# A change to a kernel

A Trainium2 kernel in raw Bass. Each change is traced through the code before it is run; then its result is given, and at the end why.

## The inputs

From the reference program:

~~~python
D_MODEL = 1024
BATCH = 1
SEQ = 2048
DEPTH = 1
CTX_LEN = 256
GRID_W = 64
CONV_WIDTH = 512
HGRN_WIDTH = 512
MIX_WIDTH = CONV_WIDTH + HGRN_WIDTH
HGRN_HEAD_DIM = 128
HGRN_HEADS = HGRN_WIDTH // HGRN_HEAD_DIM
CONV_K = 31
CONV_PAD = (CONV_K - 1) // 2
CHUNK = 64
N_EXPERTS = 16
EXPERT_FF = D_MODEL
CAPACITY_FACTOR = 2
N_MOD = 6
EPS = 1e-6
OFF_CONV_A = 0
OFF_CONV_B = OFF_CONV_A + CONV_WIDTH
OFF_Q = OFF_CONV_B + CONV_WIDTH
OFF_I = OFF_Q + HGRN_WIDTH
OFF_FF = OFF_I + HGRN_WIDTH
OFF_FB = OFF_FF + HGRN_WIDTH
OFF_G = OFF_FB + HGRN_WIDTH
IN_COLS = OFF_G + HGRN_WIDTH
kernel_name = 'hymba_conformer_hgrn2_ecmoe_dit'
_drawn_inputs = setup_inputs
def setup_inputs(seed: int = 0) -> dict:
    key = jax.random.key(seed)
    ks = jax.random.split(key, 21)
    f32 = jnp.float32
    def nrm(k, shape, scale):
        return jax.random.normal(k, shape, f32) * scale
    return {
        'x': nrm(ks[0], (BATCH, SEQ, D_MODEL), 1.0),
        'c': nrm(ks[1], (BATCH, D_MODEL), 1.0),
        'ctx': nrm(ks[2], (BATCH, CTX_LEN, D_MODEL), 1.0),
        'c_ctx': nrm(ks[3], (D_MODEL,), 1.0),
        'ada_w': nrm(ks[4], (DEPTH, D_MODEL, N_MOD * D_MODEL), D_MODEL ** -0.5),
        'ada_b': nrm(ks[5], (DEPTH, N_MOD * D_MODEL), 0.02),
        'norm1_g': 1.0 + nrm(ks[6], (DEPTH, D_MODEL), 0.02),
        'w_in': nrm(ks[7], (DEPTH, D_MODEL, IN_COLS), D_MODEL ** -0.5),
        'conv_taps': nrm(ks[8], (DEPTH, CONV_K, CONV_WIDTH), CONV_K ** -0.5),
        'conv_bias': nrm(ks[9], (DEPTH, CONV_WIDTH), 0.02),
        'conv_ln_g': 1.0 + nrm(ks[10], (DEPTH, CONV_WIDTH), 0.02),
        'conv_ln_b': nrm(ks[11], (DEPTH, CONV_WIDTH), 0.02),
        'hgrn_lb_logits': nrm(ks[12], (DEPTH + 1, 2, HGRN_WIDTH), 0.5),
        'hgrn_norm_g': 1.0 + nrm(ks[13], (DEPTH, HGRN_WIDTH), 0.02),
        'w_out': nrm(ks[14], (DEPTH, MIX_WIDTH, D_MODEL), MIX_WIDTH ** -0.5),
        'norm2_g': 1.0 + nrm(ks[15], (DEPTH, D_MODEL), 0.02),
        'router_w': nrm(ks[16], (DEPTH, D_MODEL, N_EXPERTS), D_MODEL ** -0.5),
        'w_gate': nrm(ks[17], (DEPTH, N_EXPERTS, D_MODEL, EXPERT_FF), D_MODEL ** -0.5),
        'w_up': nrm(ks[18], (DEPTH, N_EXPERTS, D_MODEL, EXPERT_FF), D_MODEL ** -0.5),
        'w_down': nrm(ks[19], (DEPTH, N_EXPERTS, EXPERT_FF, D_MODEL), EXPERT_FF ** -0.5),
        'final_g': 1.0 + nrm(ks[20], (D_MODEL,), 0.02),
    }
def setup_inputs(seed=0):
    import zlib
    import numpy as np
    out = dict(_drawn_inputs(seed))
    spreads = {}
    factors = {'ctx': 6.908,
     'c_ctx': 5.569,
     'norm1_g': 2.703,
     'conv_bias': 16.882,
     'conv_ln_g': 34.736,
     'conv_ln_b': 38.463,
     'hgrn_norm_g': 13.742,
     'final_g': 8.747,
     'norm2_g': 8.0}
    for name, (base, spread) in spreads.items():
        noise = np.random.default_rng([zlib.crc32(name.encode()), seed]).standard_normal(out[name].shape)
        drawn = base * np.exp(spread * noise) if base else spread * noise
        out[name] = __import__('jax').numpy.asarray(drawn.astype(out[name].dtype))
    for name, factor in factors.items():
        out[name] = (out[name] * factor).astype(out[name].dtype)
    return out
~~~

## The kernel

This version passes the check below. Parts that the changes do not touch are left out, as marked.

~~~python
from contextlib import ExitStack
import concourse.bass as bass
from concourse import mybir
F32 = mybir.dt.float32
BF16 = mybir.dt.bfloat16
I32 = mybir.dt.int32
U32 = mybir.dt.uint32
ACT = mybir.ActivationFunctionType
ALU = mybir.AluOpType
AX = mybir.AxisListType
P = 128
D = 1024
KD = D // P
T = 2048
TC = 256
NT = T // P
SEG = 512
NSEG = T // SEG
CW = 512
NCT = CW // P
HEADS = 4
# ... lines 22 to 32 left out
class Mem:
    def __init__(self, nc, ctx):
        self.nc, self.ctx = nc, ctx
    def sb(self, name, shape, dt=F32):
        return self.ctx.enter_context(self.nc.sbuf_tensor(name, shape, dt))
    def ps(self, name, shape, dt=F32):
        return self.ctx.enter_context(self.nc.psum_tensor(name, shape, dt))
    def sem(self, name):
        return self.nc.alloc_semaphore(name)
    def sems(self, name, n):
        return [self.sem(f"{name}{i}") for i in range(n)]
def wait(engine, sem, value):
    if not (isinstance(value, int) and value <= 0):
        engine.wait_ge(sem, value)
def peeled(engine, n, one):
    one(0)
    with engine.Fori(1, n) as i:
        one(i)
def triple(nc, out, pairs):
    n = len(pairs)
    for k, (lh, ll, rh, rl) in enumerate(pairs):
        nc.tensor.matmul(out, lh, rh, start=(k == 0), stop=False)
# ... lines 55 to 132 stand in the diff
                nc.scalar.activation(cth[:], cc[:], ACT.Tanh, scale=0.5).then_inc(c_th, 1)
# ... lines 134 to 190 stand in the diff
                                          pt[q][:].rearrange("p (a s j) -> p a s j", a=4, s=2)[:, :, :, 0])\
                        .then_inc(modc_sb, 1)
                dve.wait_ge(modc_sb, 4)
                dve.wait_ge(col_in, 16)
                nc.vector.scalar_tensor_tensor(A1[:], modc[:, KD:2 * KD, :], 1.0,
# ... lines 196 to 245 stand in the diff
                        j = 4 * q + a
                        last = nc.tensor.transpose(pt[q][:, a * P:(a + 1) * P], modrow[:, j * P:(j + 1) * P], K["ident"][:])
                    last.then_inc(modc_ps, 1)
                tiles = 0
                for g, (t0, n) in enumerate(groups):
                    tiles += n
                    pe.wait_ge(xn_ok, tiles)
                    for k in range(KD):
# ... lines 254 to 281 stand in the diff
        th = m.sb("th", [P, 2, SEG])
        u = m.sb("u", [P, 2, T])
        co = m.sb("co", [P, NCT, T])
# ... lines 285 to 294 stand in the diff
        pb = [m.ps(f"pb{i}", [P, SEG]) for i in range(2)]
        pmu, pva = pa, pb
# ... lines 297 to 319 stand in the diff
                        sp.wait_ge(ml_ok, q + 1)
                        for part, buf in ((0, mh), (1, ml)):
                            dst = scr["mixed"][4 * n:4 * n + 4, :, part, c, :]
                            sp.dma_start(dst.rearrange("t p j -> p t j"),
# ... lines 324 to 327 left out
            def _(pool):
                with nc.allow_non_contiguous_dma(reason="per-channel constants into columns"):
                    for c in range(NCT):
                        pool.dma_start(taps[:, c, :], I["conv_taps"][0, :, c * P:(c + 1) * P].rearrange("k p -> p k"))\
                            .then_inc(par_in, 16)
# ... lines 333 to 350 stand in the diff
                    act.wait_ge(w_in[s % 4], 16 * (s // 4 + 1))
                    if 8 <= s < 12:
                        act.wait_ge(ab_ps, NSEG * ((s - 8) // 2 + 1))
# ... lines 354 to 366 stand in the diff
                    for n in range(NSEG):
                        q = c * NSEG + n
                        act.wait_ge(ab_ps, q + 1)
                        if q >= 2:
                            act.wait_ge(u_ok, q - 1)
# ... lines 372 to 386 stand in the diff
                        act.wait_ge(xc_ok, q + 1)
                        if q >= 2:
                            act.wait_ge(va_ps, q - 1)
                        nc.scalar.activation(sq[:, q % 2], co[:, c, n * SEG:(n + 1) * SEG], ACT.Square).then_inc(sq_ok, 1)
                        if c == 1 and n >= 1:
                            job(ln_job(n - 1, 4))
# ... lines 393 to 404 left out
                    for c in range(NCT):
# ... lines 406 to 413 left out
                        nc.scalar.activation(tl[:, q % 2], y[:, q % 2], ACT.Tanh).then_inc(t_ok, 1)
                        if c >= 1:
                            cast(q - 1)
                    cast(n * NCT + NCT - 1)
                    job(ln_job(n, 2))
                    job(ln_job(n, 3))
# ... lines 420 to 425 stand in the diff
                    dve.wait_ge(w_hi, s + 1)
                    w = SLAB[s][1]
                    nc.vector.tensor_tensor(wlo[:, w], wst[:, s % 4], whi[:, w], ALU.subtract).then_inc(w_lo, 1)
                for s in range(4):
                    w_split(s)
                dve.wait_ge(par_in, 16 * (NCT + 3))
# ... lines 432 to 482 left out
                for n in range(NSEG):
# ... lines 484 to 503 left out
                    low(n * NCT + NCT - 1)
            @block.tensor
            def _(pe):
# ... lines 507 to 523 stand in the diff
                    last.then_inc(job_ps, 1)
                for c in range(NCT):
                    pe.wait_ge(w_lo, (2, 4, 10, 12)[c])
                    for n in range(NSEG):
# ... lines 528 to 530 left out
                        t0 = TC + n * SEG
                        for s, bank in ((2 * c % 4, pa), (2 * c % 4 + 1, pb)):
                            last = triple(nc, bank[q % 2][:], [
# ... lines 534 to 541 stand in the diff
                def mean(n):
                    if n >= 2:
                        pe.wait_ge(xc_ok, NCT * (n - 1))
                    for c in range(NCT):
                        last = nc.tensor.matmul(pmu[n % 2][:], K["mean_cw"][:], co[:, c, n * SEG:(n + 1) * SEG],
                                                start=(c == 0), stop=(c == NCT - 1))
# ... lines 548 to 573 left out
    READ = [2, 1, 3, 0]
# ... lines 575 to 601 left out
    first, seen = [], set()
    for d, s in UNITS:
        first.append(s not in seen)
# ... lines 605 to 607 left out
        wst = m.sb("hwst", [P, 2, KD, P])
# ... lines 609 to 623 left out
        S = m.sb("S", [P, 2, ST + 1, P])
# ... lines 625 to 644 left out
        pj, pk, pat, pm = m.ps("pj", [P, SEG]), m.ps("pk", [P, SEG]), m.ps("pat", [P, SEG]), m.ps("hpm", [P, SEG])
        hpar_in, lb_ok, msk_ok, zero_ok = m.sem("hpar_in"), m.sem("lb_ok"), m.sem("msk_ok"), m.sem("zero_ok")
        hd_ok, pf_ok, ng_ok = m.sem("hd_ok"), m.sem("pf_ok"), m.sem("ng_ok")
        w_in, w_hi, w_lo = m.sems("hw_in", 2), m.sem("hw_hi"), m.sem("hw_lo")
# ... lines 649 to 660 left out
        wv = I["w_in"][0].rearrange("(k p) n -> p k n", p=P)
# ... lines 662 to 696 left out
                def load(h):
                    wait(sp, u_ps, U(h, 2 - NU))
                    hv = scr["v"][bass.ds(h, 1)].rearrange("h p t d -> p (h t) d")
                    hq = scr["q"][bass.ds(h, 1)].rearrange("h p t -> p (h t)")
                    sp.dma_start(v[:, 0:TC // P, :], hv[:, 0:TC // P, :]).then_inc(vc_in, 16)
                    start = isinstance(h, int) and h == 0
                    for n, s in enumerate((0, 3, 1, 2) if start else READ):
                        if not start and s:
                            wait(sp, qh_ok, h * NX - 3 + n)
                            sp.dma_start(qT[:, s * SEG:(s + 1) * SEG], hq[:, s * SEG:(s + 1) * SEG]).then_inc(q_in[s], 16)
                        t0 = TC // P + s * (SEG // P)
                        if not start:
                            wait(sp, o_ps, h * NX - 3 + n)
                        sp.dma_start(v[:, t0:t0 + SEG // P, :], hv[:, t0:t0 + SEG // P, :]).then_inc(v_in[s], 16)
                        if start or not s:
                            sp.dma_start(qT[:, s * SEG:(s + 1) * SEG], hq[:, s * SEG:(s + 1) * SEG]).then_inc(q_in[s], 16)
# ... lines 713 to 778 left out
                def normed(r, j):
                    wait(pool, rs_ok, r * NSEG + j + 1)
                    nc.gpsimd.tensor_tensor(of[:, j], of[:, j], rsb[:, j % 2], ALU.mult).then_inc(y_ok, 1)
# ... lines 782 to 1080 left out
                        last = nc.tensor.transpose(pk[:, t * P:(t + 1) * P], KK[:, p, t * P:(t + 1) * P], K["ident"][:])
# ... lines 1082 to 1160 left out
def outproj_stage(nc, K, I, scr):
    with nc.cleanup_on_exit(), ExitStack() as ctx:
        m = Mem(nc, ctx)
        wst = m.sb("owst", [P, 2, KD, SEG])
        whi = m.sb("owhi", [P, KD, D], BF16)
# ... lines 1166 to 1171 stand in the diff
        x1 = m.sb("x1", [P, 2, D])
        junk = m.sb("ojunk", [P, D])
        st = m.sb("st", [P, 2, 4])
        h2 = m.sb("h2", [P, 2, D])
        row32 = m.sb("row", [P, 2, ROWW], I32)
        row = row32[:].bitcast(BF16)
        prob = row32[:, :, D:ROWW].bitcast(F32)
        h2T = m.sb("h2T", [P, D])
# ... lines 1180 to 1183 left out
        ptp = m.ps("ptp", [P, 2, SEG])
# ... lines 1185 to 1190 stand in the diff
            m.sems("ors", 2), m.sems("ohn", 2), m.sems("oh2", 2))
        hi_ok, lo_ok, tp_ps, tp_ok, lg_ps, mx_ok, ex_ok, ri_ok, pr_ok, pt_ps, pt_ok = (
            m.sems("ohi", 2), m.sems("olo", 2), m.sems("otp", 2), m.sems("otc", 2), m.sems("olg", 2), m.sems("omx", 2),
            m.sems("oex", 2), m.sems("ori", 2), m.sems("opr", 2), m.sems("oppt", 2), m.sems("optc", 2))
        x1_out, row_out = m.sems("x1_out", 2), m.sems("orow_out", 2)
        pT_out = m.sem("pT_out")
        wv = I["w_out"][0].rearrange("(k p) n -> p k n", p=P)
# ... lines 1198 to 1210 left out
        with nc.Block() as block:
            @block.sync
            def _(sp):
# ... lines 1214 to 1217 left out
                for w in range(4):
                    c, ks = piece(w)
                    sp.dma_start(wst[:, c, ks], wv[:, ks, c * SEG:(c + 1) * SEG]).then_inc(w_in[w], 16)
                    if w == 1:
# ... lines 1222 to 1227 stand in the diff
                def load_x(t, p, n):
                    wait(sp, x1_ok[p], n)
                    sp.dma_start(xt[:, p], tile_rows(I["x"][0], t)).then_inc(x_in[p], 16)
                def store_x1(t, p, n):
                    wait(sp, x1_ok[p], n + 1)
                    sp.dma_start(tile_rows(scr["y"], t), x1[:, p]).then_inc(x1_out[p], 16)
# ... lines 1234 to 1236 left out
                    sp.dma_start(tile_rows(scr["rows"], t), row32[:, p]).then_inc(row_out[p], 16)
# ... lines 1238 to 1257 left out
                sp.dma_start(scr["pT"], pT[:]).then_inc(pT_out, 16)
                for s in range(2):
                    wait(sp, x1_out[s], 16 * NT // 2)
                    wait(sp, row_out[s], 16 * NT // 2)
# ... lines 1262 to 1268 stand in the diff
                    wait(pool, x1_out[p], n * 16)
                    wait(pool, hn_ok[p], n)
                    nc.gpsimd.tensor_tensor(x1[:, p], xt[:, p], t1[:, p], ALU.add).then_inc(x1_ok[p], 1)
                    wait(pool, hn_ok[p], n + 1)
                    nc.gpsimd.tensor_tensor(h2[:, p], h2[:, p], mrow[:, 2], ALU.add).then_inc(h2_ok[p], 1)
                steps(pool, lambda t, p, n, have: front(t, p, n) if have[0] else None)
            @block.scalar
            def _(act):
                for w in range(4):
                    c, ks = piece(w)
                    wait(act, w_in[w], 16)
                    nc.scalar.activation(whi[:, ks, c * SEG:(c + 1) * SEG], wst[:, c, ks], ACT.Copy).then_inc(w_hi, 1)
                def front(t, p, n):
# ... lines 1282 to 1306 left out
            def _(dve):
                for w in range(4):
                    c, ks = piece(w)
# ... lines 1310 to 1316 stand in the diff
                    nc.vector.tensor_tensor(t1[:, p], pout[p][:].rearrange("p a j -> p (a j)"), mrow[:, 0], ALU.mult)\
                        .then_inc(t1_ok[p], 1)
                def front(t, p, n):
                    wait(dve, sd_ok[p], n + 1)
                    nc.vector.reciprocal(st[:, p, 2:3], st[:, p, 1:2]).then_inc(rs_ok[p], 1)
# ... lines 1322 to 1350 left out
            def _(pe):
                def project(p, n, c):
# ... lines 1353 to 1357 left out
                    last = triple(nc, pout[p][:, c, :], [
# ... lines 1359 to 1362 left out
                def turn(p, n):
                    wait(pe, h2_ok[p], n + 1)
                    wait(pe, tp_ok[1 - p], n + p)
                    for k in range(KD):
                        last = nc.tensor.transpose(ptp[:, k // 4, (k % 4) * P:(k % 4 + 1) * P], h2[:, p, k * P:(k + 1) * P],
                                                   K["ident"][:])
# ... lines 1369 to 1375 stand in the diff
                        last = nc.tensor.matmul(plg, h2T[:, k * P:(k + 1) * P], rw[:, k, :], start=(k == 0),
                                                stop=(k == KD - 1))
                    last.then_inc(lg_ps[p], 1)
# ... lines 1379 to 1381 left out
                    nc.tensor.transpose(ppt, prob[:, p, :], K["ident"][:]).then_inc(pt_ps[p], 1)
# ... lines 1383 to 1401 left out
    def __init__(self, m, I):
        self.mats = [I["w_gate"], I["w_up"], I["w_gate"], I["w_up"], I["w_down"], I["w_down"]]
        self.st = m.sb("mwst", [P, self.NS, KD, self.FH])
        self.hi = m.sb("mwhi", [P, self.NB, KD, self.FH], BF16)
        self.lo = m.sb("mwlo", [P, self.NB, KD, self.FH], BF16)
        self.loaded, self.hi_ok, self.lo_ok = m.sems("mw_in", self.NS), m.sem("mw_hi"), m.sems("mw_lo", self.NS)
    def load(self, sp, e, b):
        src = self.mats[b][0, bass.ds(e, 1), :, :].rearrange("e (k p) n -> p (e k) n", p=P)
        c = self.HALF_OF[b] * self.FH
        sp.dma_start(self.st[:, b % self.NS], src[:, :, c:c + self.FH]).then_inc(self.loaded[b % self.NS], 16)
# ... lines 1412 to 1428 left out
        before = m.sb("before", [P, P])
# ... lines 1430 to 1555 left out
                    last = nc.tensor.transpose(ptr[:, half, :], slot[:, half * P:(half + 1) * P], K["ident"][:])
# ... lines 1557 to 1559 left out
    wst, whi, wlo, w_in, w_hi, w_lo = EW.st, EW.hi, EW.lo, EW.loaded, EW.hi_ok, EW.lo_ok
# ... lines 1561 to 1563 left out
        rows = rows32[:].bitcast(BF16)
# ... lines 1565 to 1604 left out
        late = whi[:, 0:2].rearrange("p b k n -> p (b k n)").bitcast(F32)
        junk = wlo[:, 0:2].rearrange("p b k n -> p (b k n)").bitcast(F32)
# ... lines 1607 to 1609 left out
        def experts(engine, prep, body, last=None):
# ... lines 1611 to 1935 left out
def build(nc, I, out, debug=False):
    kind = "ExternalOutput" if debug else "Internal"
    scr = {
        "modrows": nc.dram_tensor("s_modrows", [8, SEG], F32, kind=kind).ap(),
        "q": nc.dram_tensor("s_q", [HEADS, P, T], F32, kind=kind).ap(),
        "g": nc.dram_tensor("s_g", [HEADS, P, T], F32, kind=kind).ap(),
        "v": nc.dram_tensor("s_v", [HEADS, P, TC // P + NT, P], F32, kind=kind).ap(),
        "mixed": nc.dram_tensor("s_mixed", [NT, P, 2, KD, P], BF16, kind=kind).ap(),
        "rows": nc.dram_tensor("s_rows", [T, ROWW], I32, kind=kind).ap(),
        "pT": nc.dram_tensor("s_pT", [NE, T], F32, kind=kind).ap(),
        "y": nc.dram_tensor("s_y", [T, D], F32, kind=kind).ap(),
    }
    with ExitStack() as whole:
        m = Mem(nc, whole)
        K = {"ident": m.sb("ident", [P, P]), "identb": m.sb("identb", [P, P], BF16), "ones": m.sb("ones", [P, P]),
             "mean_cw": m.sb("mean_cw", [P, P]), "mean_p": m.sb("mean_p", [P, P]), "eps": m.sb("eps", [P, 1]),
             "const_ok": m.sem("const_ok"), "n_const": 8}
        with nc.Block() as block:
            @block.gpsimd
            def _(pool):
# ... lines 1956 to 1959 left out
                for t in ("ident", "identb"):
                    nc.gpsimd.affine_select(out=K[t][:], in_=K[t][:], compare_op=ALU.not_equal, fill=1.0, base=0,
                                            pattern=[[-1, P]], channel_multiplier=1).then_inc(K["const_ok"], 1)
        with ExitStack() as mixer:
# ... lines 1964 to 1971 stand in the diff
        K["R"] = m.sb("R", [P, NE, NT, 4], BF16)
        with nc.cleanup_on_exit(), ExitStack() as experts:
            EW = ExpertWeights(Mem(nc, experts), I)
            topk_stage(nc, K, I, scr, EW)
            moe_stage(nc, K, I, scr, EW, out)
# ... lines 1977 to 1994 left out
~~~

## The check

Each version is built for the chip and then run in the instruction-level simulator with its race detector on. The run must end, and the outputs must be finite and agree with the reference within bounds. A version can fail by a data race, a semaphore race, a deadlock, NaN or inf, wrong values, a read of memory that it has not written, or a refusal by the build. The simulator fills memory that was never written with NaN and refuses most reads of bytes that still belong to an earlier tile.

## Change 1, to the kernel above

~~~diff
--- before.py
+++ after.py
@@ -55,78 +55,78 @@
         nc.tensor.matmul(out, lh, rl, start=False, stop=False)
         last = nc.tensor.matmul(out, ll, rh, start=False, stop=(k == n - 1))
     return last
-def modulate_stage(nc, K, I, scr):
-    NCH = 12
+def modulate_stage(nc, K, I, scr, CW_):
+    NCH = 4
     groups = [(0, 2)] + [(2 + 4 * s, 4) for s in range(NSEG)]
+    NQ = len(groups) * KD
     with nc.cleanup_on_exit(), ExitStack() as ctx:
         m = Mem(nc, ctx)
         cc = m.sb("cc", [P, 2, KD])
         cth = m.sb("cth", [P, 2, KD])
-        csil = m.sb("csil", [P, 2, KD])
-        crep = m.sb("crep", [P, KD, P])
         cmix = m.sb("cmix", [P, KD, P])
-        ada = m.sb("ada", [P, 2, KD, SEG])
-        adab = m.sb("adab", [1, 2, SEG])
+        big = m.sb("big", [P, NCH, KD, SEG])
+        xc = m.sb("xc", [P, 2, D])
+        x1 = m.sb("xg1", [P, 4, D])
         modrow = m.sb("modrow", [P, 2 * D])
+        adab = modrow[0:1].rearrange("p (n e) -> p n e", e=SEG)
         modc = m.sb("modc", [P, 2 * KD, 2])
         n1c = m.sb("n1c", [P, KD])
         A1 = m.sb("A1", [P, KD, 2])
-        n2r = m.sb("n2r", [P, D])
-        rows = m.sb("rows", [P, 2, SEG])
-        xb = m.sb("xb", [P, 2, 4, D])
-        junk = m.sb("junk", [P, D])
+        junk = m.sb("junk", [P, D], BF16)
         ss = m.sb("ss", [P, 5, 4])
         rstd = m.sb("rstd", [P, 5, 4])
-        hf = m.sb("hf", [P, 2, SEG])
+        hf = m.sb("hf", [P, 4, SEG])
         pm = [m.ps(f"pm{i}", [P, SEG]) for i in range(2)]
         pt = [m.ps(f"pt{i}", [P, SEG]) for i in range(4)]
-        c_in, col_in, n2_in = m.sem("c_in"), m.sem("col_in"), m.sem("n2_in")
-        ada_in, x_in = m.sems("ada_in", 2), m.sems("x_in", 2)
-        c_th, c_sil, c_rep = m.sem("c_th"), m.sem("c_sil"), m.sem("c_rep")
+        csil = K["csil"]
+        c_in, col_in, adab_in, ada_in, x_in = (m.sem("c_in"), m.sem("col_in"), m.sem("adab_in"), m.sems("ada_in", NCH),
+                                               m.sems("x_in", len(groups)))
+        c_th, c_sil, c_mix = m.sem("c_th"), m.sem("c_sil"), m.sem("c_mix")
         mod_ps, mod_sb, modc_ps, modc_sb = m.sem("mod_ps"), m.sem("mod_sb"), m.sem("modc_ps"), m.sem("modc_sb")
-        row_out = m.sems("row_out", 2)
         a1_ok, ss_ok, std_ok, rstd_ok, xn_ok = m.sem("a1_ok"), m.sem("ss_ok"), m.sem("std_ok"), m.sem("rstd_ok"), m.sem("xn_ok")
-        tp_ps, hi_ok, hf_ok, lo_ok = m.sem("tp_ps"), m.sem("hi_ok"), m.sem("hf_ok"), m.sem("lo_ok")
+        tp_ps, hi_ok, hf_ok, lod_ok, lop_ok = (m.sem("tp_ps"), m.sem("hi_ok"), m.sem("hf_ok"), m.sem("lod_ok"),
+                                               m.sem("lop_ok"))
         ada_v = I["ada_w"][0].rearrange("(p k) e -> p k e", k=KD)
-        def chunks_with(g):
-            return [] if g == 0 else [2 + 2 * g, 3 + 2 * g]
+        def rows_of(g):
+            if g < 2:
+                return (xc, x1)[g][:]
+            return big[:, g - 2].rearrange("p k e -> p (k e)").rearrange("p (n d) -> p n d", d=D)
+        def on_dve(q):
+            return q % 4 == 3
+        def pool_los(q):
+            return 3 * (q // 4) + min(3, q % 4 + 1)
+        def lo(engine, q):
+            g, k = divmod(q, KD)
+            t0, n = groups[g]
+            engine.tensor_tensor(K["hlo"][:, k, t0 * P:(t0 + n) * P], hf[:, q % 4, 0:n * P],
+                                 K["hhi"][:, k, t0 * P:(t0 + n) * P], ALU.subtract)\
+                .then_inc(lod_ok if on_dve(q) else lop_ok, 1)
         with nc.Block() as block:
             @block.sync
             def _(sp):
                 sp.dma_start(cc[:, 0, :], I["c"].rearrange("a (p k) -> (a p) k", k=KD)).then_inc(c_in, 16)
                 sp.dma_start(cc[:, 1, :], I["c_ctx"].rearrange("(p k) -> p k", k=KD)).then_inc(c_in, 16)
-                def load_ada(n):
-                    if n >= 2:
-                        sp.wait_ge(mod_ps, n - 1)
-                    sp.dma_start(ada[:, n % 2], ada_v[:, :, n * SEG:(n + 1) * SEG]).then_inc(ada_in[n % 2], 16)
-                    sp.dma_start(adab[:, n % 2], I["ada_b"][:, n * SEG:(n + 1) * SEG]).then_inc(ada_in[n % 2], 16)
-                def load_x(g):
-                    t0, n = groups[g]
+                for n in range(NCH):
+                    sp.dma_start(big[:, n], ada_v[:, :, n * SEG:(n + 1) * SEG]).then_inc(ada_in[n], 16)
+                    if n == 0:
+                        sp.dma_start(adab, I["ada_b"][:, 0:NCH * SEG].rearrange("a (n e) -> a n e", e=SEG))\
+                            .then_inc(adab_in, 16)
+                for g, (t0, n) in enumerate(groups):
                     src = I["ctx"][0] if g == 0 else I["x"][0, (t0 - 2) * P:(t0 - 2 + n) * P, :]
                     if g >= 2:
-                        sp.wait_ge(tp_ps, KD * (g - 1))
-                    sp.dma_start(xb[:, g % 2, 0:n, :], src.rearrange("(n p) d -> p n d", p=P)).then_inc(x_in[g % 2], 16)
-                load_ada(0)
-                load_ada(1)
-                load_x(0)
-                load_x(1)
-                load_ada(2)
-                load_ada(3)
-                for g in range(1, 5):
-                    for n in chunks_with(g):
-                        load_ada(n)
-                    if g + 1 < 5:
-                        load_x(g + 1)
+                        sp.wait_ge(mod_ps, g - 1)
+                    sp.dma_start(rows_of(g), src.rearrange("(n p) d -> p n d", p=P)).then_inc(x_in[g], 16)
+                for s in range(4):
+                    CW_.load(sp, s)
             @block.gpsimd
             def _(pool):
                 with nc.allow_non_contiguous_dma(reason="1024 single norm weights into columns"):
                     pool.dma_start(n1c[:], I["norm1_g"][0].rearrange("(k p) -> p k", p=P)).then_inc(col_in, 16)
-                pool.dma_start(n2r[:], I["norm2_g"][0].partition_broadcast(P)).then_inc(n2_in, 16)
-                for n in range(4, NCH):
-                    pool.wait_ge(mod_sb, n + 1)
-                    pool.dma_start(scr["modrows"][n - 4:n - 3, :], rows[0:1, n % 2, :]).then_inc(row_out[n % 2], 16)
-                for s in range(2):
-                    pool.wait_ge(row_out[s], 16 * (NCH - 4) // 2)
+                for q in range(NQ):
+                    if not on_dve(q):
+                        pool.wait_ge(hi_ok, q + 1)
+                        pool.wait_ge(hf_ok, q + 1)
+                        lo(nc.gpsimd, q)
             @block.scalar
             def _(act):
                 act.wait_ge(c_in, 32)
@@ -134,57 +134,55 @@
                 def square(g, j):
                     t0, n = groups[g]
                     if j == 0:
-                        act.wait_ge(x_in[g % 2], 16 * (g // 2 + 1))
+                        act.wait_ge(x_in[g], 16)
                     if t0 + j:
                         act.wait_ge(ss_ok, t0 + j)
-                    nc.scalar.activation(junk[:], xb[:, g % 2, j, :], ACT.Square, accum_out=ss[:, g, j:j + 1])\
+                    nc.scalar.activation(junk[:], rows_of(g)[:, j, :], ACT.Square, accum_out=ss[:, g, j:j + 1])\
                         .then_inc(ss_ok, 1)
                     if j == n - 1:
                         act.wait_ge(ss_ok, t0 + n)
                         act.wait_ge(K["const_ok"], K["n_const"])
                         nc.scalar.activation(ss[:, g, 0:n], ss[:, g, 0:n], ACT.Sqrt, bias=K["eps"][:, 0:1],
                                              scale=1.0 / D).then_inc(std_ok, 1)
-                for j in range(groups[0][1]):
-                    square(0, j)
+                for g in range(2):
+                    for j in range(groups[g][1]):
+                        square(g, j)
+                act.wait_ge(a1_ok, 1)
                 for g, (t0, n) in enumerate(groups):
-                    if g == 0:
-                        act.wait_ge(a1_ok, 1)
                     s = 0 if g else 1
                     for k in range(KD):
                         q = g * KD + k
                         act.wait_ge(tp_ps, q + 1)
                         nc.scalar.activation(K["hhi"][:, k, t0 * P:(t0 + n) * P], pt[q % 4][:, 0:n * P], ACT.Identity,
                                              bias=modc[:, k, s:s + 1], scale=A1[:, k, s:s + 1]).then_inc(hi_ok, 1)
-                        if k < 4 and g + 1 < len(groups):
+                        if k < 4 and 1 <= g < len(groups) - 1:
                             square(g + 1, k)
             @block.vector
             def _(dve):
                 dve.wait_ge(c_th, 1)
                 nc.vector.scalar_tensor_tensor(csil[:], cth[:], 1.0, cc[:], ALU.add, ALU.mult).then_inc(c_sil, 1)
                 dve.wait_ge(c_sil, 1)
-                nc.vector.tensor_scalar(crep[:], csil[:, 0, :].unsqueeze(2).broadcast_to([P, KD, P]), 0.5, None,
-                                        ALU.mult).then_inc(c_rep, 1)
                 for s in range(2):
                     nc.vector.tensor_scalar(cmix[:, :, 64 * s:64 * s + 64],
                                             csil[:, s, :].unsqueeze(2).broadcast_to([P, KD, 64]), 0.5, None,
-                                            ALU.mult).then_inc(c_rep, 1)
+                                            ALU.mult).then_inc(c_mix, 1)
                 def mod_out(n):
                     dve.wait_ge(mod_ps, n + 1)
-                    src = pm[n % 2][:]
-                    if n < 4:
-                        ins = nc.vector.tensor_copy(modrow[:, n * SEG:(n + 1) * SEG], src)
-                    else:
-                        if n >= 6:
-                            dve.wait_ge(row_out[n % 2], 16 * ((n - 4) // 2))
-                        if n in (8, 9):
-                            dve.wait_ge(n2_in, 16)
-                            ins = nc.vector.scalar_tensor_tensor(rows[:, n % 2, :], src, 1.0,
-                                                                 n2r[:, (n - 8) * SEG:(n - 7) * SEG], ALU.add, ALU.mult)
-                        else:
-                            ins = nc.vector.tensor_copy(rows[:, n % 2, :], src)
-                    ins.then_inc(mod_sb, 1)
-                for n in range(4):
+                    nc.vector.tensor_copy(modrow[:, n * SEG:(n + 1) * SEG], pm[n % 2][:]).then_inc(mod_sb, 1)
+                def inverse(g):
+                    n = groups[g][1]
+                    dve.wait_ge(std_ok, g + 1)
+                    nc.vector.reciprocal(rstd[:, g, 0:n], ss[:, g, 0:n]).then_inc(rstd_ok, 1)
+                    dve.wait_ge(rstd_ok, g + 1)
+                def normed(g, j):
+                    row = rows_of(g)[:, j, :]
+                    nc.vector.tensor_scalar(row, row, rstd[:, g, j:j + 1], None, ALU.mult).then_inc(xn_ok, 1)
+                for n in range(NCH - 1):
                     mod_out(n)
+                inverse(0)
+                for j in range(groups[0][1]):
+                    normed(0, j)
+                mod_out(NCH - 1)
                 for q in range(4):
                     dve.wait_ge(modc_ps, q + 1)
                     nc.vector.tensor_copy(modc[:, 4 * q:4 * q + 4, :],
@@ -196,50 +194,42 @@
                                                n1c[:].unsqueeze(2).broadcast_to([P, KD, 2]), ALU.add, ALU.mult)\
                     .then_inc(a1_ok, 1)
                 dve.wait_ge(a1_ok, 1)
-                def inverse(g):
-                    n = groups[g][1]
-                    dve.wait_ge(std_ok, g + 1)
-                    nc.vector.reciprocal(rstd[:, g, 0:n], ss[:, g, 0:n]).then_inc(rstd_ok, 1)
-                    dve.wait_ge(rstd_ok, g + 1)
-                def normed(g, j):
-                    nc.vector.tensor_scalar(xb[:, g % 2, j, :], xb[:, g % 2, j, :], rstd[:, g, j:j + 1], None,
-                                            ALU.mult).then_inc(xn_ok, 1)
-                inverse(0)
-                for j in range(groups[0][1]):
-                    normed(0, j)
+                inverse(1)
+                for j in range(groups[1][1]):
+                    normed(1, j)
                 for g, (t0, n) in enumerate(groups):
                     s = 0 if g else 1
                     for k in range(KD):
                         q = g * KD + k
-                        dve.wait_ge(hi_ok, q + 1)
-                        nc.vector.tensor_scalar(hf[:, q % 2, 0:n * P], pt[q % 4][:, 0:n * P], A1[:, k, s:s + 1],
+                        dve.wait_ge(tp_ps, q + 1)
+                        if q >= 4:
+                            if on_dve(q):
+                                dve.wait_ge(lod_ok, q // 4)
+                            else:
+                                dve.wait_ge(lop_ok, pool_los(q - 4))
+                        nc.vector.tensor_scalar(hf[:, q % 4, 0:n * P], pt[q % 4][:, 0:n * P], A1[:, k, s:s + 1],
                                                 modc[:, k, s:s + 1], ALU.mult, ALU.add).then_inc(hf_ok, 1)
-                        dve.wait_ge(hf_ok, q + 1)
-                        nc.vector.tensor_tensor(K["hlo"][:, k, t0 * P:(t0 + n) * P], hf[:, q % 2, 0:n * P],
-                                                K["hhi"][:, k, t0 * P:(t0 + n) * P], ALU.subtract).then_inc(lo_ok, 1)
-                        if k >= KD - 4 and g + 1 < len(groups):
+                        if on_dve(q):
+                            dve.wait_ge(hi_ok, q + 1)
+                            dve.wait_ge(hf_ok, q + 1)
+                            lo(nc.vector, q)
+                        if k >= KD - 4 and 1 <= g < len(groups) - 1:
                             if k == KD - 4:
                                 inverse(g + 1)
                             normed(g + 1, k - (KD - 4))
-                    for c in chunks_with(g):
-                        mod_out(c)
             @block.tensor
             def _(pe):
                 pe.wait_ge(K["const_ok"], K["n_const"])
-                pe.wait_ge(c_rep, 3)
-                def mod_mm(n, ks=range(KD)):
-                    if 0 in ks:
-                        pe.wait_ge(ada_in[n % 2], 32 * (n // 2 + 1))
-                        if n >= 2:
-                            pe.wait_ge(mod_sb, n - 1)
-                    w = cmix if n < 4 else crep
-                    for k in ks:
-                        nc.tensor.matmul(pm[n % 2][:], w[:, k, :], ada[:, n % 2, k, :], start=(k == 0), stop=False)
-                    if KD - 1 in ks:
-                        nc.tensor.matmul(pm[n % 2][:], K["ones"][0:1, :], adab[0:1, n % 2, :], start=False,
-                                         stop=True).then_inc(mod_ps, 1)
-                for n in range(4):
-                    mod_mm(n)
+                pe.wait_ge(c_mix, 2)
+                pe.wait_ge(adab_in, 16)
+                for n in range(NCH):
+                    pe.wait_ge(ada_in[n], 16)
+                    if n >= 2:
+                        pe.wait_ge(mod_sb, n - 1)
+                    for k in range(KD):
+                        nc.tensor.matmul(pm[n % 2][:], cmix[:, k, :], big[:, n, k, :], start=(k == 0), stop=False)
+                    nc.tensor.matmul(pm[n % 2][:], K["ones"][0:1, :], adab[0:1, n, :], start=False, stop=True)\
+                        .then_inc(mod_ps, 1)
                 pe.wait_ge(mod_sb, 4)
                 for q in range(4):
                     for a in range(4):
@@ -254,28 +244,48 @@
                         q = g * KD + k
                         if q >= 4:
                             pe.wait_ge(hf_ok, q - 3)
+                            pe.wait_ge(hi_ok, q - 3)
                         else:
                             pe.wait_ge(modc_sb, 4)
                         for j in range(n):
                             last = nc.tensor.transpose(pt[q % 4][:, j * P:(j + 1) * P],
-                                                       xb[:, g % 2, j, k * P:(k + 1) * P], K["ident"][:])
+                                                       rows_of(g)[:, j, k * P:(k + 1) * P], K["ident"][:])
                         last.then_inc(tp_ps, 1)
-                        for c in chunks_with(g)[2 * k // KD:2 * k // KD + 1]:
-                            first = 2 * k % KD
-                            mod_mm(c, range(first, first + 2))
-def conv_stage(nc, K, I, scr):
+class ConvWeights:
     SLAB = [(COL_A, 0), (COL_B, 1), (COL_A + P, 2), (COL_B + P, 3)]
     SLAB += [(COL_I + h * P, 4 + h) for h in range(HEADS)]
     SLAB += [(COL_A + 2 * P, 0), (COL_B + 2 * P, 1), (COL_A + 3 * P, 2), (COL_B + 3 * P, 3)]
     SLAB += [(COL_Q + h * P, h) for h in range(HEADS)] + [(COL_G + h * P, 4 + h) for h in range(HEADS)]
+    def __init__(self, m, I):
+        self.st = m.sb("wst", [P, 4, KD, P])
+        self.loaded = m.sems("cw_in", 4)
+        self.src = I["w_in"][0].rearrange("(k p) n -> p k n", p=P)
+    def load(self, sp, s):
+        col = self.SLAB[s][0]
+        sp.dma_start(self.st[:, s % 4], self.src[:, :, col:col + P]).then_inc(self.loaded[s % 4], 16)
+def conv_stage(nc, K, I, scr, CW_):
+    SLAB = CW_.SLAB
     JV = 2 + NT
-    JOBS = JV + 2 * HEADS * NSEG
-    WITH_U = 3 * NSEG
+    NMOD = 8
+    FIRST_MOD = 6
+    KIND, AFTER_U = [], []
+    for q in range(NCT * NSEG):
+        start = len(KIND)
+        if q >= NSEG:
+            KIND.append(("v", q - NSEG))
+        if 0 <= q - FIRST_MOD < NMOD:
+            KIND.append(("mod", q - FIRST_MOD))
+        AFTER_U.append(range(start, len(KIND)))
+    WITH_U = len(KIND)
+    KIND += [("v", j) for j in range(NCT * NSEG - NSEG, JV)]
+    V_END = len(KIND)
+    KIND += [("q", r) for r in range(HEADS * NSEG)] + [("g", r) for r in range(HEADS * NSEG)]
+    JOBS = len(KIND)
     WITH_TAPS = 17
     WITH_LN = 5
     with nc.cleanup_on_exit(), ExitStack() as ctx:
         m = Mem(nc, ctx)
-        wst = m.sb("wst", [P, 4, KD, P])
+        wst = CW_.st
         whi = m.sb("whi", [P, 8, KD, P], BF16)
         wlo = m.sb("wlo", [P, 8, KD, P], BF16)
         jb = m.sb("jb", [P, 2, SEG])
@@ -285,10 +295,12 @@
         taps = m.sb("taps", [P, NCT, TAPS])
         cb = m.sb("cb", [P, NCT])
         lg = m.sb("lg", [P, 2, NCT])
-        sq = m.sb("sq", [P, 2, SEG])
-        rs = m.sb("rs", [P, 2, SEG])
-        y = m.sb("y", [P, 2, SEG])
-        tl = m.sb("tl", [P, 2, SEG])
+        late = m.sb("late", [P, 4, 2, SEG])
+        sq, rs, y, tl = (late[:, i] for i in range(4))
+        ada = late[:].rearrange("p a b j -> p (a b j)").rearrange("p (s k e) -> p s k e", s=2, k=KD)
+        msum = m.sb("msum", [P, 2, SEG])
+        adab = m.sb("adab", [1, 2, SEG])
+        half = m.sb("half", [P, 1])
         mh = m.sb("mh", [P, 2, SEG], BF16)
         ml = m.sb("ml", [P, 2, SEG], BF16)
         pa = [m.ps(f"pa{i}", [P, SEG]) for i in range(2)]
@@ -297,23 +309,26 @@
         pjob = [m.ps(f"pjob{i}", [P, SEG]) for i in range(4)]
         job_ps, job_ok, job_out = m.sem("job_ps"), m.sem("job_ok"), m.sems("job_out", 2)
         par_in, par_ok = m.sem("par_in"), m.sem("par_ok")
-        w_in, w_hi, w_lo = m.sems("cw_in", 4), m.sem("cw_hi"), m.sem("cw_lo")
+        w_in, w_hi, w_lo = CW_.loaded, m.sem("cw_hi"), m.sem("cw_lo")
+        ada_in, adab_in, ada_ok, msum_ok, half_ok = (m.sems("cada_in", 2), m.sems("cadab_in", 2), m.sem("cada_ok"),
+                                                     m.sem("msum_ok"), m.sem("half_ok"))
         ab_ps, b_th, u_ok, tap_ok = m.sem("ab_ps"), m.sem("b_th"), m.sem("u_ok"), m.sem("tap_ok")
         mu_ps, xc_ok, sq_ok, va_ps, sd_ok, rs_ok = (m.sem("mu_ps"), m.sem("xc_ok"), m.sem("sq_ok"), m.sem("va_ps"),
                                                     m.sem("sd_ok"), m.sem("rs_ok"))
         y_ok, yh_ok, t_ok, o_ok, mh_ok, ml_ok = (m.sem("y_ok"), m.sem("yh_ok"), m.sem("t_ok"), m.sem("o_ok"),
                                                  m.sem("mh_ok"), m.sem("ml_ok"))
         m_out = m.sems("m_out", 2)
-        wv = I["w_in"][0].rearrange("(k p) n -> p k n", p=P)
+        EH = SEG // 2
+        ada_v = I["ada_w"][0].rearrange("(p k) e -> p k e", k=KD)
+        mod_job = [j for j in range(JOBS) if KIND[j][0] == "mod"]
         def ln_job(n, j):
             return WITH_U + WITH_TAPS + n * WITH_LN + j
         with nc.Block() as block:
             @block.sync
             def _(sp):
-                for s, (col, _) in enumerate(SLAB):
-                    if s >= 4:
-                        sp.wait_ge(w_lo, s - 3)
-                    sp.dma_start(wst[:, s % 4], wv[:, :, col:col + P]).then_inc(w_in[s % 4], 16)
+                for s in range(4, len(SLAB)):
+                    sp.wait_ge(w_lo, s - 3)
+                    CW_.load(sp, s)
                 for n in range(NSEG):
                     for c in range(NCT):
                         q = n * NCT + c
@@ -333,18 +348,36 @@
                     pool.dma_start(cb[:], I["conv_bias"][0].rearrange("(c p) -> p c", p=P)).then_inc(par_in, 16)
                     pool.dma_start(lg[:, 0, :], I["conv_ln_g"][0].rearrange("(c p) -> p c", p=P)).then_inc(par_in, 16)
                     pool.dma_start(lg[:, 1, :], I["conv_ln_b"][0].rearrange("(c p) -> p c", p=P)).then_inc(par_in, 16)
-                for j in range(JOBS):
-                    pool.wait_ge(job_ok, j + 1)
-                    if j < JV:
-                        dst = scr["v"][:, :, j, :].rearrange("h p d -> p h d")
-                        src = jb[:, j % 2].rearrange("p (h d) -> p h d", h=HEADS)
-                    else:
-                        what, r = ("q", j - JV) if j < JV + HEADS * NSEG else ("g", j - JV - HEADS * NSEG)
-                        dst = scr[what][r // NSEG, :, r % NSEG * SEG:(r % NSEG + 1) * SEG]
-                        src = jb[:, j % 2]
-                    pool.dma_start(dst, src).then_inc(job_out[j % 2], 16)
-                for i in range(2):
-                    pool.wait_ge(job_out[i], 16 * (JOBS // 2))
+                def load_ada(e):
+                    n, h = divmod(e, 2)
+                    c0 = (4 + n) * SEG + h * EH
+                    if e >= 2:
+                        pool.wait_ge(ada_ok, 4 * (e - 1))
+                    pool.dma_start(ada[:, h], ada_v[:, :, c0:c0 + EH]).then_inc(ada_in[h], 16)
+                    if h == 0:
+                        if n >= 2:
+                            pool.wait_ge(job_ps, mod_job[n - 2] + 1)
+                        pool.dma_start(adab[:, n % 2], I["ada_b"][:, (4 + n) * SEG:(5 + n) * SEG]).then_inc(adab_in[n % 2], 16)
+                nc.gpsimd.memset(half[:], 0.5).then_inc(half_ok, 1)
+                load_ada(0)
+                load_ada(1)
+                for e in range(2 * NMOD):
+                    n, h = divmod(e, 2)
+                    a = ada[:, h]
+                    pool.wait_ge(ada_in[h], 16 * (n + 1))
+                    nc.gpsimd.tensor_tensor(a, a, K["csil"][:, 0, :].unsqueeze(2).broadcast_to([P, KD, EH]), ALU.mult)\
+                        .then_inc(ada_ok, 1)
+                    pool.wait_ge(ada_ok, 4 * e + 1)
+                    nc.gpsimd.tensor_tensor(a[:, 0:4], a[:, 0:4], a[:, 4:8], ALU.add).then_inc(ada_ok, 1)
+                    pool.wait_ge(ada_ok, 4 * e + 2)
+                    nc.gpsimd.tensor_tensor(a[:, 0:2], a[:, 0:2], a[:, 2:4], ALU.add).then_inc(ada_ok, 1)
+                    pool.wait_ge(ada_ok, 4 * e + 3)
+                    if h == 0 and n >= 2:
+                        pool.wait_ge(job_ps, mod_job[n - 2] + 1)
+                    nc.gpsimd.tensor_tensor(msum[:, n % 2, h * EH:(h + 1) * EH], a[:, 0], a[:, 1], ALU.add)\
+                        .then_inc(ada_ok, 1)
+                    if e + 2 < 2 * NMOD:
+                        load_ada(e + 2)
             @block.scalar
             def _(act):
                 def w_split(s):
@@ -354,13 +387,25 @@
                     elif 12 <= s < 16:
                         act.wait_ge(ab_ps, NSEG * NCT)
                     elif s >= 16:
-                        act.wait_ge(job_ps, JV)
+                        act.wait_ge(job_ps, V_END)
                     nc.scalar.activation(whi[:, SLAB[s][1]], wst[:, s % 4], ACT.Copy).then_inc(w_hi, 1)
                 def job(j):
                     act.wait_ge(job_ps, j + 1)
                     if j >= 2:
                         act.wait_ge(job_out[j % 2], 16 * (j // 2))
-                    nc.scalar.activation(jb[:, j % 2], pjob[j % 4][:], ACT.Copy).then_inc(job_ok, 1)
+                    what, r = KIND[j]
+                    rows = slice(0, 1) if what == "mod" else slice(0, P)
+                    nc.scalar.activation(jb[rows, j % 2], pjob[j % 4][rows], ACT.Copy).then_inc(job_ok, 1)
+                    src = jb[rows, j % 2]
+                    if what == "v":
+                        dst = scr["v"][:, :, r, :].rearrange("h p d -> p h d")
+                        src = src.rearrange("p (h d) -> p h d", h=HEADS)
+                    elif what == "mod":
+                        dst = scr["modrows"][r:r + 1, :]
+                    else:
+                        dst = scr[what][r // NSEG, :, r % NSEG * SEG:(r % NSEG + 1) * SEG]
+                    act.wait_ge(job_ok, j + 1)
+                    act.dma_start(dst, src).then_inc(job_out[j % 2], 16)
                 for s in range(4):
                     w_split(s)
                 for c in range(NCT):
@@ -372,15 +417,16 @@
                         nc.scalar.activation(th[:, q % 2], pb[q % 2][:], ACT.Tanh, scale=0.5).then_inc(b_th, 1)
                         if c == 0:
                             w_split(4 + n)
-                        else:
-                            job(q - NSEG)
+                        for j in AFTER_U[q]:
+                            job(j)
                     if c < 2:
                         w_split(8 + 2 * c)
                         w_split(9 + 2 * c)
                 for j in range(WITH_U, WITH_U + WITH_TAPS):
                     job(j)
-                    for s in {WITH_U: (12, 13, 14, 15), JV: (16, 17, 18, 19)}.get(j, ()):
+                    for s in {WITH_U: (12, 13, 14, 15), V_END: (16, 17, 18, 19)}.get(j, ()):
                         w_split(s)
+                act.wait_ge(ada_ok, 8 * NMOD)
                 for n in range(NSEG):
                     for c in range(NCT):
                         q = n * NCT + c
@@ -420,6 +466,8 @@
                 job(ln_job(NSEG - 1, 4))
                 for j in range(ln_job(NSEG, 0), JOBS):
                     job(j)
+                for i in range(2):
+                    act.wait_ge(job_out[i], 16 * (JOBS // 2))
             @block.vector
             def _(dve):
                 def w_split(s):
@@ -507,17 +555,23 @@
                 def job(j):
                     if j >= 4:
                         pe.wait_ge(job_ok, j - 3)
-                    bank = pjob[j % 4]
-                    if j < JV:
+                    bank, (what, r) = pjob[j % 4], KIND[j]
+                    if what == "v":
                         pe.wait_ge(w_lo, 8)
-                        tok = slice(j * P, (j + 1) * P)
+                        tok = slice(r * P, (r + 1) * P)
                         last = triple(nc, bank[:].rearrange("p (h d) -> p h d", h=HEADS), [
                             (K["hhi"][:, k, tok], K["hlo"][:, k, tok], whi[:, 4:8, k, :], wlo[:, 4:8, k, :])
                             for k in range(KD)])
+                    elif what == "mod":
+                        pe.wait_ge(half_ok, 1)
+                        pe.wait_ge(adab_in[r % 2], 16 * (r // 2 + 1))
+                        pe.wait_ge(ada_ok, 8 * (r + 1))
+                        nc.tensor.matmul(bank[0:1, :], half[:, 0:1], msum[:, r % 2], start=True, stop=False)
+                        last = nc.tensor.matmul(bank[0:1, :], K["ones"][0:1, 0:1], adab[0:1, r % 2, :], start=False, stop=True)
                     else:
-                        r, n = divmod(j - JV, NSEG)
-                        pe.wait_ge(w_lo, 13 + r)
-                        w, t0 = SLAB[12 + r][1], TC + n * SEG
+                        slab, n = (0 if what == "q" else HEADS) + r // NSEG, r % NSEG
+                        pe.wait_ge(w_lo, 13 + slab)
+                        w, t0 = SLAB[12 + slab][1], TC + n * SEG
                         last = triple(nc, bank[:], [
                             (whi[:, w, k, :], wlo[:, w, k, :], K["hhi"][:, k, t0:t0 + SEG], K["hlo"][:, k, t0:t0 + SEG])
                             for k in range(KD)])
@@ -534,8 +588,8 @@
                                 (whi[:, s, k, :], wlo[:, s, k, :], K["hhi"][:, k, t0:t0 + SEG],
                                  K["hlo"][:, k, t0:t0 + SEG]) for k in range(KD)])
                         last.then_inc(ab_ps, 1)
-                        if c >= 1:
-                            job(q - NSEG)
+                        for j in AFTER_U[q]:
+                            job(j)
                 for j in range(WITH_U, WITH_U + WITH_TAPS):
                     job(j)
                 pe.wait_ge(tap_ok, NCT * TAPS)
@@ -1166,6 +1220,7 @@
         wlo = m.sb("owlo", [P, KD, D], BF16)
         rw = m.sb("rw", [P, KD, NE])
         mrow = m.sb("mrow", [P, 3, D])
+        n2r = m.sb("n2r", [P, D])
         xt = m.sb("xt", [P, 2, D])
         mx = m.sb("mx", [P, 2, 2, KD, P], BF16)
         t1 = m.sb("t1", [P, 2, D])
@@ -1185,6 +1240,7 @@
         plg = m.ps("plg", [P, SEG])[:, 0:NE]
         ppt = m.ps("ppt", [P, SEG])[0:NE, 0:P]
         w_in, w_hi, w_lo, r_in = m.sems("ow_in", 4), m.sem("ow_hi"), m.sem("ow_lo"), m.sem("or_in")
+        sc_ok = m.sem("osc_ok")
         x_in, m_in = m.sems("ox_in", 2), m.sems("om_in", 2)
         out_ps, t1_ok, x1_ok, ss_ok, sd_ok, rs_ok, hn_ok, h2_ok = (
             m.sems("oo_ps", 2), m.sems("ot1", 2), m.sems("ox1", 2), m.sems("oss", 2), m.sems("osd", 2),
@@ -1222,6 +1278,7 @@
                         for t in range(2):
                             load_mixed(t, t, 0)
                 sp.dma_start(rw[:], I["router_w"][0].rearrange("(k p) e -> p k e", p=P)).then_inc(r_in, 16)
+                sp.dma_start(n2r[:], I["norm2_g"][0].partition_broadcast(P)).then_inc(r_in, 16)
                 for j, r in enumerate((0, 2, 1)):
                     sp.dma_start(mrow[:, j], scr["modrows"][2 * r:2 * r + 2, :].rearrange("a n -> (a n)")
                                  .partition_broadcast(P)).then_inc(r_in, 16)
@@ -1262,7 +1319,7 @@
                 wait(sp, pT_out, 16)
             @block.gpsimd
             def _(pool):
-                wait(pool, r_in, 64)
+                wait(pool, r_in, 80)
                 def front(t, p, n):
                     wait(pool, x_in[p], n * 16 + 16)
                     wait(pool, t1_ok[p], n + 1)
@@ -1310,7 +1367,9 @@
                     wait(dve, w_hi, w + 1)
                     nc.vector.tensor_tensor(wlo[:, ks, c * SEG:(c + 1) * SEG], wst[:, c, ks],
                                             whi[:, ks, c * SEG:(c + 1) * SEG], ALU.subtract).then_inc(w_lo, 1)
-                wait(dve, r_in, 64)
+                wait(dve, r_in, 80)
+                nc.vector.scalar_tensor_tensor(mrow[:, 1], mrow[:, 1], 1.0, n2r[:], ALU.add, ALU.mult).then_inc(sc_ok, 1)
+                wait(dve, sc_ok, 1)
                 def gated(t, p, n):
                     wait(dve, out_ps[p], n + 1)
                     wait(dve, x1_ok[p], n)
@@ -1369,7 +1428,7 @@
                     last.then_inc(tp_ps[p], 1)
                 def logits(p, n):
                     if isinstance(n, int) and n == 0:
-                        wait(pe, r_in, 64)
+                        wait(pe, r_in, 80)
                     wait(pe, tp_ok[p], n + 1)
                     wait(pe, ex_ok[1 - p], n + p)
                     for k in range(KD):
@@ -1964,8 +2023,11 @@
             mm = Mem(nc, mixer)
             K["hhi"] = mm.sb("hhi", [P, KD, TC + T], BF16)
             K["hlo"] = mm.sb("hlo", [P, KD, TC + T], BF16)
-            modulate_stage(nc, K, I, scr)
-            conv_stage(nc, K, I, scr)
+            K["csil"] = mm.sb("csil", [P, 2, KD])
+            with nc.cleanup_on_exit(), ExitStack() as front:
+                CW_ = ConvWeights(Mem(nc, front), I)
+                modulate_stage(nc, K, I, scr, CW_)
+                conv_stage(nc, K, I, scr, CW_)
             heads_stage(nc, K, I, scr)
         outproj_stage(nc, K, I, scr)
         K["place"] = m.sb("place", [P, NE, NT])
~~~

### Trace

1. The hunks in order.
- `modulate_stage` head: `NCH` 12→4; new `big`, `xc`, `x1`; `adab` aliases partition 0 of `modrow`; `hf` 4 slots; `junk` bf16; `lod_ok`, `lop_ok`; new SP loads; the `lo` subtract is shared by Pool and DVE.
- ACT/DVE: squares of groups 0 and 1 come first; `crep` and the row outputs go, with `row_out` and `n2_in`.
- DVE loop: the wait before the read of `pt[q % 4]` becomes `tp_ps` in place of `hi_ok`; PE modulation loop.
- PE transposes gain a `hi_ok` wait; `ConvWeights`; job table `KIND`.
- conv buffers: `late` (`sq`, `rs`, `y`, `tl`, `ada`), `msum`, `adab`, `half`.
- conv semaphores; SP loads start at s=4.
- conv Pool: `ada` loads and reduction.
- conv ACT (three hunks): job stores, `ada_ok` and `job_out` waits.
- conv PE (two hunks): "mod" jobs, `AFTER_U`.
- outproj (six hunks): `n2r`, `sc_ok`, `r_in` 64→80.
- `build`: `csil` and `CW_` span both stages.

2. Does SBUF fit? Bytes per partition. Shared: `hhi`+`hlo` 73728, constants 2308, `csil` 64, `wst` 16384, sum 92484. Modulate adds `big` 65536, `xc` 8192, `x1` 16384, `modrow` 8192, `cmix` 4096, `hf` 8192, `junk` 2048, small tiles 512: 205636. Conv adds `whi`+`wlo` 32768, `jb` 4096, `th` 4096, `u` 16384, `co` 32768, `taps`/`cb`/`lg` 544, `late` 16384, `msum` 4096, `adab` 4096, `half` 4, `mh`+`ml` 4096: 211816. About 208 KiB is usable, so about 1,000 bytes remain before any padding. Both fit on the printed sizes.

3. Is the `adab` alias overwritten early? The DMA writes 2048 floats into partition 0 of `modrow`; PE waits `adab_in` 16. The matmul reading `adab[0:1, n, :]` carries `mod_ps`, and `mod_out(n)` writes the same columns after `dve.wait_ge(mod_ps, n + 1)`. Chunk n is read before it is replaced.

4. Is `big` reloaded under its readers? g=2 goes to `big[:, 0]` after `mod_ps` 1, g=4 to `big[:, 2]` after `mod_ps` 3. Chunk g−2 ends at count g−1, and matmuls complete in program order. Each group has its own `x_in[g]`, waited at 16. Closed.

5. Can the reordered front lock up? `inverse(0)` needs `std_ok` 1, which needs only `x_in[0]` and `const_ok`. `xn_ok` reaches 2, 6, 10, 14, 18, equal to `tiles`. For g=1, ACT squares group 2 at k=0..3 and raises `std_ok` to 3; DVE asks for 3 at k=4 and norms at k=4..7; PE asks `xn_ok` 10 at q=16. No cycle forms.

6. Is `hf` reused safely? Slot q%4 is rewritten after `lo(q − 4)`. q=4 waits `lop_ok` `pool_los(0)`=1, q=6 waits 3, q=7 waits `lod_ok` 1, q=8 waits `pool_los(4)`=4, q=38 waits `pool_los(34)`=27, q=39 waits `lod_ok` 9. Pool makes three increments per four q, so the counts match. Both `lo` callers wait `hi_ok` and `hf_ok` at q+1, and all three operands lie in SBUF, legal for GpSimd.

7. Who reads `pt[q % 4]`, and in what order? Each `pt` is 512 fp32, one bank, all 128 partitions.
- ACT: `act.wait_ge(tp_ps, q + 1)`, then the `Identity` activation reads `pt[q % 4][:, 0:n * P]`.
- DVE: `dve.wait_ge(tp_ps, q + 1)`, then `tensor_scalar(hf[...], pt[q % 4][:, 0:n * P], ...)`.
The removed line `dve.wait_ge(hi_ok, q + 1)` put the DVE read after the ACT read. Does anything else do so? At q=0 DVE has no further wait. At q=3 the `hi_ok` wait comes after the `tensor_scalar`. At q=4, `lop_ok` 1 implies only `hi_ok` 1, the read of q=0. At q=39, `lod_ok` 9 implies `hi_ok` 36. In the other direction ACT waits on no `hf_ok`; through PE, `tp_ps` q+1 implies only `hf_ok` q−3. The added `pe.wait_ge(hi_ok, q - 3)` guards the next transpose into the bank, not the two readers. The Trainium skill, "PSUM — Partial Sum Buffer", states that a ScalarE read and a VectorE read on one bank and quadrant at once raise the collision error, and that colliding readers mostly get wrong data. Both engines are released by the same increment, so all 40 trips hold an unordered pair on one bank, first on `pt[0]` at q=0.

8. The prefetch `CW_.load(sp, s)` for s=0..3 is not waited in modulate. `wst` and `loaded` belong to `front`, which outlives the stage, and conv ACT waits `w_in[s % 4]` at 16 before reading. What the stage's cleanup does with semaphores it did not allocate is not printed.

9. Job table. q=4..15 give v 0..11, q=6..13 give mod 0..7: `WITH_U`=20, `V_END`=26, `JOBS`=58. `ln_job(0, 0)`=37, `ln_job(4, 0)`=57, so the tail loop runs j=57. Each `job_out` ends at 16·29. Job 26 is "q" slab 0 and needs `w_lo` 13, split after job 20; "g" starts at job 42 and needs 17, split after job 26. The DVE side of those splits is left out. The ACT store follows `act.wait_ge(job_ok, j + 1)`, which orders it after the copy.

10. Pool reduction. `late` holds 4096 floats, 2×8×256, matching `EH`=256. `load_ada(e)` waits `ada_ok` 4(e−1), the end of step e−2 on that half: e=2 waits 4, e=15 waits 56. `load_ada(4)` runs after e=2 with `ada_ok` 12 and waits for mod job 0, which needs 8. `load_ada(14)` runs at 52 and waits for mod job 5, which needs 48. `msum` slot n%2 is rewritten behind the same `job_ps` wait. `csil` is written in modulate as twice the SiLU, and `half` supplies 0.5. The [128,1] stationary operand writes partition 0 of the bank, and ACT copies only that row. `sq` is written after `ada_ok` 64; the writers of `rs` and `y` are left out. The printed counts hold.

11. outproj. Five DMAs give `r_in` 80, the full count. `mrow[:, 1]` comes from rows 4 and 5, the old n=8, 9, so the moved scale lands on the same data. DVE waits `sc_ok`; the later reader of `mrow[:, 1]` is left out.

12. Weighing. Space is tight but fits, and no cycle or wrong count was found. Step 7 shows two engines reading one PSUM bank with nothing between them, on every schedule and in the first stage, ahead of all conv and outproj code. Padding in the conv allocation is a lesser, unproven risk. The remaining doubt is whether the detector counts read against read. The forecast is a PSUM bank conflict on `pt[0]`.

Verdict before the run: it fails with a data race (chance of passing: 17 in 100).

### Result

The version failed with a data race.

~~~text
PsumBankConflict: PSUM bank conflict (core 0): DVE READ(pt0) and the earlier Activation READ(pt0) both use PSUM bank 2, partitions 0-31, and nothing orders them: the earlier instruction is Activation instruction #10 and engine DVE is only synchronized with Activation instructions through #9.
Prior Instruction I-217 : ACT Activation wait:S[tp_ps]>=1 out=[dt.bfloat16@hhi_set:[[18432, 128], [1, 256]]] in=[dt.float32@pt0_set:[[512, 128], [1, 256]], dt.float32@modc_set+1:[[32, 128], [1, 1]], dt.float32@A1_set+1:[[16, 128], [1, 1]], 0] func=ActivationFunctionType.Identity  update:S[hi_ok]++1
Current Instruction I-372 : DVE TensorScalarPtr wait:S[tp_ps]>=1 out=[dt.float32@hf_set:[[2048, 128], [1, 256]]] in=[dt.float32@pt0_set:[[512, 128], [1, 256]], dt.float32@A1_set+1:[[16, 128], [1, 1]], dt.float32@modc_set+1:[[32, 128], [1, 1]]] op0=AluOpType.mult reverse0=False op1=AluOpType.add reverse1=False apply_transpose=False is_tensor_scalar_addr=False is_scalar_tensor_tensor=False is_tensor_tensor_scan=False negate_second_output=False  update:S[hf_ok]++1
~~~

## Trying a fix

Step 7 already found this: I-217 on ACT and I-372 on DVE both read `pt0` after `tp_ps` 1, and DVE is synchronized with Activation only through #9, one short of #10. A repair has to order the two reads of every trip; `hi_ok` at q+1 does so.

~~~diff
--- before.py
+++ after.py
@@ -202,5 +202,5 @@
                     for k in range(KD):
                         q = g * KD + k
-                        dve.wait_ge(tp_ps, q + 1)
+                        dve.wait_ge(hi_ok, q + 1)
                         if q >= 4:
                             if on_dve(q):
~~~

The ACT read raises `hi_ok` to q+1, so the DVE read of the same bank now follows it, and `tp_ps` q+1 is implied through ACT. ACT waits on `tp_ps`, loads and its own counts, never on `hf_ok` of the same q, so no cycle forms. Counts and space stay as they were. The risk left is a fault in the conv or outproj parts that this first failure hid, some of whose lines are left out. Chance of passing: 83 in 100.

The patched version passed the check.

The run confirms that this wait suffices in the simulator, not on a chip, where the patched version was not run. It is a cure, giving up the overlap of the two reads that caused the fault. The rest of the change stays; the check needed no other edit.

The forecast's "ACT waits on `tp_ps`, loads and its own counts" omits `a1_ok` 1 from DVE and `const_ok`; neither makes a cycle. Its doubt about conv and outproj rested partly on left-out lines.

## Why change 1 failed

The rule comes from the Trainium skill, "PSUM — Partial Sum Buffer": two engines may not access one bank and quadrant at once, read against read included. A run on a chip could be harmed when the accesses overlap.

Before the change, `dve.wait_ge(hi_ok, q + 1)` held the DVE read behind the activation. With that wait back, `hf_ok` implies `hi_ok` at the same count, so `pe.wait_ge(hi_ok, q - 3)` is redundant.

The trace in hindsight. Step 7 decided it, with the right pair, tile and trip.

Two "only" claims are false, without effect on the outcome. Step 5, "needs only `x_in[0]` and `const_ok`": ACT first waits `c_in` 32. Step 7, "implies only `hf_ok` q−3": at q=16 PE also waits `xn_ok` 10, raised by a DVE instruction issued after the `hf` write of q=15; the read of q=16 stays unordered.

The sums 205636 and 211816 recount correctly, taking the unprinted `TAPS` as 31. Step 8 rested on a cleanup that is not printed, and steps 9 to 11 leaned in part on left-out lines.

The first run settles that the detector counts read against read. The build accepted the allocation, and the patched version keeps the conv and outproj code, clearing those doubts in the simulator alone.

To carry over. When a change moves a ScalarE or VectorE reader of a PSUM tile onto the producer's semaphore, check whether another engine still accesses the same bank and quadrant with nothing that orders the two; a wait, a chain of waits or a barrier must order the two accesses, even when both are reads.
